# A change to a kernel

A Trainium2 kernel in Tile for eight cores. Each change is traced through the code before it is run; then its result is given, and at the end why.

## The inputs

From the reference program:

~~~python
D_MODEL = 2048
BATCH = 1
SEQ = 256
DEPTH = 2
N_MIXERS = 2
HGRN_EXPAND = 128
HGRN_HEADS = D_MODEL // HGRN_EXPAND
HGRN_F_DIM = HGRN_HEADS * HGRN_EXPAND
HGRN_I_DIM = D_MODEL
HGRN_HEAD_I = HGRN_I_DIM // HGRN_HEADS
CHUNK = 64
CONV_WIDTH = 3
D_FF = 5632
EPS = 1e-6
N_HGRN = (DEPTH + 1) // 2
N_SC = DEPTH // 2
kernel_name = "hgrn2_shortconv_interleaved_trunk"
_drawn_inputs = setup_float32
def setup_float32(seed: int = 0) -> dict:
    key = jax.random.key(0)
    ks = jax.random.split(key, 16)
    f32 = jnp.float32
    def w(k, shape, fan_in):
        return jax.random.normal(k, shape, f32) * (fan_in ** -0.5)
    def gain(k, shape):
        return 1.0 + 0.02 * jax.random.normal(k, shape, f32)
    return {
        "x": jax.random.normal(ks[0], (BATCH, SEQ, D_MODEL), f32),
        "norm_mix": gain(ks[1], (DEPTH, D_MODEL)),
        "norm_ffn": gain(ks[2], (DEPTH, D_MODEL)),
        "hgrn_w_in": w(ks[3], (N_HGRN, D_MODEL, 2 * HGRN_F_DIM + 2 * HGRN_I_DIM), D_MODEL),
        "hgrn_lb_table": 0.1 * jax.random.normal(ks[4], (DEPTH + 1, HGRN_F_DIM), f32),
        "hgrn_out_norm": gain(ks[5], (N_HGRN, HGRN_I_DIM)),
        "hgrn_w_out": w(ks[6], (N_HGRN, HGRN_I_DIM, D_MODEL), HGRN_I_DIM),
        "sc_w_in": w(ks[7], (N_SC, D_MODEL, 3 * D_MODEL), D_MODEL),
        "sc_conv": w(ks[8], (N_SC, CONV_WIDTH, D_MODEL), CONV_WIDTH),
        "sc_w_out": w(ks[9], (N_SC, D_MODEL, D_MODEL), D_MODEL),
        "ffn_w_up": w(ks[10], (DEPTH, D_MODEL, 2 * D_FF), D_MODEL),
        "ffn_conv": w(ks[11], (DEPTH, CONV_WIDTH, 2 * D_FF), CONV_WIDTH),
        "ffn_w_down": w(ks[12], (DEPTH, D_FF, D_MODEL), D_FF),
        "final_norm": gain(ks[13], (D_MODEL,)),
    }
def setup_float32(seed=0):
    import zlib
    import numpy as np
    out = dict(_drawn_inputs(seed))
    spreads = {}
    factors = {'hgrn_lb_table': 7.612, 'hgrn_out_norm': 3.49, 'final_norm': 7.726, 'norm_ffn': 5.137}
    for name, (base, spread) in spreads.items():
        noise = np.random.default_rng([zlib.crc32(name.encode()), seed]).standard_normal(out[name].shape)
        drawn = base * np.exp(spread * noise) if base else spread * noise
        out[name] = __import__('jax').numpy.asarray(drawn.astype(out[name].dtype))
    for name, factor in factors.items():
        out[name] = (out[name] * factor).astype(out[name].dtype)
    return out
def setup_inputs():
    return {k: jnp.asarray(v).astype(jnp.bfloat16) for k, v in setup_float32(0).items()}
~~~

## The kernel

This version passes the check below. Parts that the changes do not touch are left out, as marked.

~~~python
import numpy as np
import ml_dtypes
from concourse import bass, mybir
A = mybir.AluOpType
F = mybir.ActivationFunctionType
X = mybir.AxisListType.X
BF = mybir.dt.bfloat16
F32 = mybir.dt.float32
ALL = ("core_a", "core_b", "hbm")
LEVELS = (64, 32, 16, 8)
EPS = 1e-6
FMIN = 2.0e-9
WARM = 7
DEPTH_Q = 3
def input_shard_spec():
    return {
        "hgrn_lb_table": (None, ALL),
        "hgrn_out_norm": (None, ALL),
        "hgrn_w_out": (None, None, ALL),
        "sc_conv": (None, None, ALL),
        "sc_w_out": (None, None, ALL),
        "norm_ffn": (None, ALL),
        "final_norm": (ALL,),
        "ffn_w_down": (None, ALL, None),
    }
def _constants():
    t = np.arange(128)
    T, U = t[:, None], t[None, :]
    def pre(m):
        return ((T <= U) & (T // m == U // m)).astype(np.float32)
    def suf(m):
        return ((T > U) & (T // m == U // m)).astype(np.float32)
    cols, masks = [], []
    for m in LEVELS:
        right = t[(t // m) % 2 == 1]
        left = t[(t // m) % 2 == 0]
        cols += [pre(m)[:, right], suf(m)[:, left]]
        is_left = ((t // m) % 2 == 0)[:, None]
        masks.append((is_left & (T // (2 * m) == right[None, :] // (2 * m))).astype(np.float32))
    base = np.where((U % 8) >= 4, pre(4), -suf(4))
    cols += [base, pre(128), suf(128)]
    masks.append(((T // 8 == U // 8) & (T <= U)).astype(np.float32))
    c = np.concatenate(cols + masks, axis=1).astype(ml_dtypes.bfloat16)
    return np.eye(128, dtype=np.float32).astype(ml_dtypes.bfloat16), c
def kernel(tc, ins, outs):
    nc = tc.nc
    te, ve, se, ge, sy = nc.tensor, nc.vector, nc.scalar, nc.gpsimd, nc.sync
    ident_np, const_np = _constants()
    ident_d = nc.inline_tensor(ident_np, name="ident_const")
    const_d = nc.inline_tensor(const_np, name="hier_const")
    NCC = const_np.shape[1]
    with (
        tc.sbuf_pool(name="wp", bufs=1) as wp,
        tc.sbuf_pool(name="sb", bufs=1) as sb,
        tc.sbuf_pool(name="ov", bufs=1) as ov,
        tc.psum_pool(name="ps", bufs=1) as pp,
    ):
        def T(shape, dt, name, bufs=1):
            return sb.tile(shape, dt, name=name, tag=name, bufs=bufs)
        def W(shape, name, off):
            return wp.tile(shape, BF, name=name, offset=off)
        cursor = {"e": 0, "l": 0}
        late = {}
        def nbytes(shape, dt):
            n = 4 if dt == F32 else 2
            for d in shape[1:]:
                n *= d
            return (n + 31) // 32 * 32
        def E(shape, dt, name, alias=None):
            off = cursor["e"] if alias is None else late[alias][0]
            if alias is None:
                cursor["e"] += nbytes(shape, dt)
            late[name] = (off,)
            return ov.tile(shape, dt, name=name, offset=off)
        def L(shape, dt, name, bufs=1):
            b = nbytes(shape, dt)
            if ("L", name) not in late:
                late["L", name] = [cursor["l"], 0]
                cursor["l"] += b * bufs
            st = late["L", name]
            off = st[0] + (st[1] % bufs) * b
            st[1] += 1
            return ov.tile(shape, dt, name=f"{name}_{st[1]}", offset=off)
        def acc(name):
            return pp.tile([128, 512], F32, name=name, tag="acc", bufs=6)
        def sm(name, dt=F32):
            return pp.tile([128, 512 if dt == F32 else 1024], dt, name=name, tag="sm", bufs=2)
        recv = {}
        for h in range(2):
            recv["o", h] = T([128, 8, 258], BF, f"rv_o{h}")
            recv["h", h] = T([128, 8, 258], BF, f"rv_h{h}")
            recv["h2", h] = T([128, 8, 258], BF, f"rv_g{h}")
            recv["a2a", h] = T([128, 8, 256], BF, f"rv_a{h}")
        ident = T([128, 128], BF, "ident")
        ident32 = T([128, 128], F32, "ident32")
        cst = E([128, NCC], BF, "cst")
# ... lines 97 to 102 left out
        lv = T([128, 82], F32, "lv")
        hres = T([128, 2, 256], F32, "hres")
        queue = []
        def ld(dst, src):
            i = sy.dma_start(out=dst, in_=src)
            if len(queue) >= 22:
                tc.add_manual_dep(
                    i.ins, queue[-DEPTH_Q].ins.name,
                    mybir.DependencyInfo(mybir.DependencyClass.Sync, mybir.DependencyReason.DATA),
                    reason="keep the load queue short",
                )
            queue.append(i)
        groups = [list(range(8))]
        all_recv = [t[:] for t in recv.values()]
        with tc.manual_schedule(), tc.collective(replica_groups=groups, shared_outs=all_recv, sems=16) as cc:
            slot = [0]
            def send(dst, src, a2a=False):
                s = cc.sems[slot[0]]
                slot[0] += 1
                if a2a:
                    inc = cc.remote_dma_broadcast_einops(dst[:], src[:], remote_sem=s, rearrange="R p S f -> S p R f")
                else:
                    inc = cc.remote_dma_broadcast_einops(dst[:], src[:], remote_sem=s, repeat="R p f -> S p R f")
                cc.wait_inc(s, inc, acquire=[dst[:]])
            xin = E([128, 2, 2048], BF, "xin")
            for c in range(2):
# ... lines 129 to 148 left out
            ld(xo[:], ins["x"][0].rearrange("(h t) f -> t h f", t=128)[:, :, bass.ds(pid * 256, 256)])
            def rows(r0, n, src):
                ge.dma_start(out=lvr[r0:r0 + n, :], in_=src)
            def late_rows(part, gpid):
                if part == 0:
                    rows(0, 2, ins["hgrn_out_norm"][0, :].rearrange("(r p) -> r p", p=128))
# ... lines 155 to 187 left out
            for h in range(2):
                for b in range(4):
                    px = pp.tile([128, 4, 128], BF, name="px", tag="acc", bufs=6)
# ... lines 191 to 208 left out
            def rs_from(ss, name, width=1):
                ms = T([128, width], F32, name + "_ms", 2)
                ve.tensor_scalar(out=ms[:], in0=ss, scalar1=1.0 / 2048, scalar2=EPS, op0=A.mult, op1=A.add)
                r = T([128, width], F32, name + "_rs", 2)
                ge.tensor_tensor(out=r[:], in0=ms[:], in1=mhalf[:, 0:1].to_broadcast([128, width]), op=A.pow)
                return r
            def bcast_rs(col, dst):
                p = sm("pb")
                te.matmul(p[:, 0:128], col.to_broadcast([128, 128]), ident32[:], start=True, stop=True)
                se.activation(out=dst, in_=p[:, 0:128], func=F.Copy)
# ... lines 219 to 283 left out
            NB = 512
# ... lines 285 to 291 left out
            def decay(h):
# ... lines 293 to 311 left out
                else:
                    p2 = sm("psuf")
                    te.matmul(p2[:, 0:256], cst[:, NB + 256:NB + 384], hi[h][:], start=True, stop=False)
                    te.matmul(p2[:, 0:256], cst[:, NB + 256:NB + 384], lo[h][:], start=False, stop=True)
                    se.activation(out=ksuf[:], in_=p2[:, 0:256], func=F.Exp)
            decay(0)
            decay(1)
            pg = [acc("pg0"), acc("pg1")]
            def g_proj(h):
                for j in range(2):
                    for k in range(16):
                        te.matmul(pg[h][:, j * 128:(j + 1) * 128], wparts["g"][:, k, j * 128:(j + 1) * 128],
                                  xT[:, k, h * 128:(h + 1) * 128], start=k == 0, stop=k == 15)
            gr = E([128, 2, 256], F32, "gr", "sq_junk")
            sgg = E([128, 2, 256], BF, "sgg")
            def col(i):
                return lv[:, i:i + 1]
            MK = NB + 384
            qs = [E([128, 4, 2, 64], BF, f"qs{h}") for h in range(2)]
# ... lines 331 to 335 left out
            def mults(h):
                qh = qa[:, :, h * 128:(h + 1) * 128]
                for li, m in enumerate(LEVELS):
                    o = li * 128
                    ve.tensor_tensor(
                        out=qs[h][:, li].rearrange("p h (b m) -> p h b m", m=m),
                        in0=qh.rearrange("p h (b two m) -> p h b two m", two=2, m=m)[:, :, :, 1, :],
                        in1=elv[h][:, :, o:o + 64].rearrange("p h (b m) -> p h b m", m=m), op=A.mult)
                    ve.tensor_tensor(
                        out=ksz[h][:, li].rearrange("p h (b two m) -> p h b two m", two=2, m=m)[:, :, :, 0, :],
                        in0=kk[h][:].rearrange("p h (b two m) -> p h b two m", two=2, m=m)[:, :, :, 0, :],
                        in1=elv[h][:, :, o + 64:o + 128].rearrange("p h (b m) -> p h b m", m=m), op=A.mult)
                ve.tensor_tensor(out=qb[h][:], in0=qh, in1=eq[h][:], op=A.mult)
                ve.tensor_tensor(out=kb[h][:], in0=kk[h][:], in1=ek[h][:], op=A.mult)
                if h == 0:
                    ve.tensor_tensor(out=kw[:], in0=kT[0][:], in1=ksuf[:], op=A.mult)
                else:
                    ve.tensor_tensor(out=qpre[:], in0=qh, in1=epre[:], op=A.mult)
            def amat(h):
                for j in range(2):
                    pa = acc("pa")
                    for li in range(4):
                        te.matmul(pa[:, li * 64:(li + 1) * 64], ksz[h][:, li, j, :], qs[h][:, li, j, :], start=True, stop=True)
                    te.matmul(pa[:, 256:384], kb[h][:, j, :], qb[h][:, j, :], start=True, stop=True)
                    ve.tensor_tensor(out=at[h][:, j, :], in0=pa[:, 0:384], in1=cst[:, MK:MK + 384], op=A.mult)
                if h == 0:
                    pst = sm("pst")
                    for j in range(2):
                        te.matmul(pst[:, j * 128:(j + 1) * 128], kw[:, j * 128:(j + 1) * 128], va[0][:, j * 128:(j + 1) * 128], start=True, stop=True)
                    se.activation(out=sbf[:], in_=pst[:, 0:256].rearrange("p (j v) -> p j v", j=2), func=F.Copy)
            def msg_tile():
                return T([128, 258], BF, "msg", 4)
            def stat(sqt, msg):
                p = sm("pstat")
                for j in range(2):
                    te.matmul(p[:, j:j + 1], sqt[:, j, :], ones[:], start=True, stop=True)
                ve.tensor_copy(out=msg[:, 256:258], in_=p[:, 0:2])
            def omat(h):
                po = acc("po")
                for j in range(2):
                    v_ = va[h][:, j * 128:(j + 1) * 128]
                    oj = po[:, j * 128:(j + 1) * 128]
                    te.matmul(oj, v_, at[h][:, j, 256:384], start=True, stop=False)
                    if h == 1:
                        te.matmul(oj, sbf[:, j, :], qpre[:, j, :], start=False, stop=False)
                    for li, m in enumerate(LEVELS):
                        te.matmul(oj.rearrange("p (b two m) -> p b two m", two=2, m=m)[:, :, 1, :], v_,
                                  at[h][:, j, li * 64:(li + 1) * 64].rearrange("p (b m) -> p b m", m=m),
                                  start=False, stop=li == 3)
                msg = msg_tile()
                sqt = T([128, 2, 128], BF, "sqt", 2)
                pov = po[:, 0:256].rearrange("p (j t) -> p j t", j=2)
                se.activation(out=sqt[:], in_=pov, func=F.Square)
                for j in range(2):
                    ve.scalar_tensor_tensor(out=msg[:, j * 128:(j + 1) * 128], in0=po[:, j * 128:(j + 1) * 128],
                                            scalar=col(j), in1=sgg[:, j, h * 128:(h + 1) * 128], op0=A.mult, op1=A.mult)
                stat(sqt, msg)
                send(recv["o", h], msg)
            def gate(h):
                hs = slice(h * 128, (h + 1) * 128)
                ve.tensor_tensor(out=gr[:, :, hs], in0=pg[h][:, 0:256].rearrange("p (j t) -> p j t", j=2),
                                 in1=rsxB[:, hs].unsqueeze(1).to_broadcast([128, 2, 128]), op=A.mult)
                se.activation(out=sgg[:, :, hs], in_=gr[:, :, hs], func=F.Silu)
            g_proj(0)
            mults(0)
            amat(0)
            gate(0)
            g_proj(1)
            plv = sm("plv", BF)
            te.transpose(plv[:, 0:82], lvr[:, :], ident[0:82, 0:82])
            ve.tensor_copy(out=lv[:], in_=plv[:, 0:82])
            omat(0)
            mults(1)
            amat(1)
            gate(1)
            omat(1)
            us = L([128, 11, 258], F32, "us")
            wrem = L([128, 2048], BF, "wrem")
            act = [L([128, 6, 128], BF, f"act{h}") for h in range(2)]
            us2 = L([128, 2, 258], F32, "us2")
            def late_zeros():
                for h in range(2):
                    ge.memset(act[h][64:128, 5, :], 0.0)
                ge.memset(wrem[64:128, :], 0.0)
                ge.memset(us[:, :, 0:2], 0.0)
                ge.memset(us2[:, :, 0:2], 0.0)
            rsB = {}
            def recv_rs(key, h, want_sq=False):
                st = recv[key, h][:, :, 256:258]
                ss = T([128, 1], F32, "ss", 2)
                ve.tensor_reduce(out=ss[:], in_=st, axis=mybir.AxisListType.XY, op=A.add)
                return rs_from(ss[:], "rs")
            def bcast_new(r):
                t = T([128, 128], F32, "rsBt", 4)
                bcast_rs(r[:, 0:1], t[:])
                return t
            def push_h(h, c0, key):
                hv = hres[:, :, h * 128:(h + 1) * 128]
                sqt = T([128, 2, 128], BF, "sqt", 2)
                se.activation(out=sqt[:], in_=hv, func=F.Square)
                msg = msg_tile()
                for j in range(2):
                    ve.tensor_scalar(out=msg[:, j * 128:(j + 1) * 128], in0=hres[:, j, h * 128:(h + 1) * 128],
                                     scalar1=col(c0 + j), scalar2=None, op0=A.mult)
                def finish():
                    stat(sqt, msg)
                    send(recv[key, h], msg)
                return finish
            def out_proj(wt, key, h, hooks={}):
                p = acc("pout")
                for i in range(32):
                    j, k = divmod(i, 16)
                    if i in hooks:
                        hooks[i]()
                    te.matmul(p[:, j * 128:(j + 1) * 128], wt[:, k, j * 128:(j + 1) * 128],
                              recv[key, h][:, k // 2, (k % 2) * 128:(k % 2) * 128 + 128], start=k == 0, stop=k == 15)
                return p
            def load_up(l):
                wt = W([128, 16, 1472], f"w_up{l}", 47104)
                src = ins["ffn_w_up"][l].rearrange("(k p) n -> p k n", p=128)
                for c0, cn, kk_ in ((0, 256, 4), (256, 448, 2)):
                    for k0 in range(0, 16, kk_):
                        ld(wt[:, k0:k0 + kk_, c0:c0 + cn], src[:, k0:k0 + kk_, bass.ds(pid * 704 + c0, cn)])
                        ld(wt[:, k0:k0 + kk_, 768 + c0:768 + c0 + cn], src[:, k0:k0 + kk_, bass.ds(pid * 704 + 5632 + c0, cn)])
                return wt
            def load_down(l):
                wt = W([128, 5, 2048], f"w_dn{l}", 0)
                src = ins["ffn_w_down"][l]
                for k in range(5):
                    for c in range(2):
                        ld(wt[:, k, c * 1024:(c + 1) * 1024], src[k * 128:(k + 1) * 128, c * 1024:(c + 1) * 1024])
                ld(wrem[0:64, :], src[640:704, :])
                return wt
            def ffn_up_pair(l, wt, h, key, p, rbs):
                cb = 16 + 33 * l
                nb = 2 if p < 5 else 1
                ps = acc("pup")
                offs = (p * 128, 768 + p * 128) if p < 5 else (640,)
                r = recv_rs(key, h) if h not in rbs else None
                for b in range(nb):
                    for k in range(16):
                        te.matmul(ps[:, b * 128:(b + 1) * 128], wt[:, k, offs[b]:offs[b] + 128],
                                  recv[key, h][:, k // 2, (k % 2) * 128:(k % 2) * 128 + 128], start=k == 0, stop=k == 15)
                if r is not None:
                    rbs[h] = bcast_new(r)
                t0 = 2 + h * 128
                ve.tensor_tensor(out=us[:, 2 * p:2 * p + nb, t0:t0 + 128],
                                 in0=ps[:, 0:nb * 128].rearrange("p (b t) -> p b t", b=nb),
                                 in1=rbs[h][:].unsqueeze(1).to_broadcast([128, nb, 128]), op=A.mult)
                c = L([128, 2, 128], F32, "cv", 3)
                taps = []
                for b in range(nb):
                    ix = (cb + 15 * b + p, 5) if p < 5 else (cb + 30, 1)
                    taps.append([col(ix[0] + ix[1] * k) for k in range(3)])
                    se.activation(out=c[:, b, :], in_=us[:, 2 * p + b, t0:t0 + 128], func=F.Copy, scale=taps[b][2])
                def rest():
                    sg = L([128, 128], F32, "sg", 2)
                    rows_ = 128 if p < 5 else 64
                    for b in range(nb):
                        u = us[:, 2 * p + b, :]
                        for d in (1, 2):
                            ve.scalar_tensor_tensor(out=c[:, b, :], in0=u[:, t0 - d:t0 - d + 128], scalar=taps[b][2 - d],
                                                    in1=c[:, b, :], op0=A.mult, op1=A.add)
                        if b == 0:
                            se.activation(out=sg[0:rows_, :], in_=c[0:rows_, 0, :], func=F.Silu)
                    if p < 5:
                        val = c[:, 1, :]
                    else:
                        vr = L([64, 128], F32, "vr", 2)
                        se.activation(out=vr[:], in_=c[64:128, 0, :], func=F.Copy)
                        val = vr[:]
                    ve.tensor_tensor(out=act[h][0:rows_, p, :], in0=sg[0:rows_, :], in1=val, op=A.mult)
                return rest
            def ffn_down(wt, h):
                m = L([128, 8, 256], BF, "am", 2)
                for b in range(4):
                    ps = acc("pdn")
                    for jj in range(4):
                        j = 4 * b + jj
                        for k in range(6):
                            lw = wt[:, k, j * 128:(j + 1) * 128] if k < 5 else wrem[:, j * 128:(j + 1) * 128]
                            te.matmul(ps[:, jj * 128:(jj + 1) * 128], lw, act[h][:, k, :], start=k == 0, stop=k == 5)
                    dst = m[:, 2 * b:2 * b + 2, :]
                    src = ps[:].rearrange("p (s f) -> p s f", s=2)
                    if b % 2 == 0 and h == 1:
                        ve.tensor_copy(out=dst, in_=src)
                    else:
                        se.activation(out=dst, in_=src, func=F.Copy)
                    yield b
                send(recv["a2a", h], m, a2a=True)
            def reduce_a2a(h):
                eng = ge if h == 0 else ve
                r = recv["a2a", h]
                s1 = L([128, 4, 256], BF, "s1", 2)
                s2 = L([128, 2, 256], F32, "s2", 2)
                hv = hres[:, :, h * 128:(h + 1) * 128]
                eng.tensor_tensor(out=s1[:], in0=r[:, 0:4, :], in1=r[:, 4:8, :], op=A.add)
                eng.tensor_tensor(out=s2[:], in0=s1[:, 0:2, :], in1=s1[:, 2:4, :], op=A.add)
                for q in range(2):
                    eng.tensor_tensor(out=hv, in0=hv, in1=s2[:, q, :].rearrange("p (j t) -> p j t", j=2), op=A.add)
            def rem_copy(wt):
                ve.tensor_copy(out=wt[:, :, 704:768], in_=wt[:, :, 1408:1472])
            def add_mix(p, h, rb):
                pv_ = p[:, 0:256].rearrange("p (j t) -> p j t", j=2)
                hv = hres[:, :, h * 128:(h + 1) * 128]
                if rb is not None:
                    tmp = L([128, 2, 128], F32, "mixt", 2)
                    ve.tensor_tensor(out=tmp[:], in0=pv_, in1=rb[:].unsqueeze(1).to_broadcast([128, 2, 128]), op=A.mult)
                    pv_ = tmp[:]
                ve.tensor_tensor(out=hv, in0=hv, in1=pv_, op=A.add)
            wup0 = load_up(0)
            def mixer_out(wt, scaled, c0):
                fin = None
                for h in range(2):
                    r = recv_rs("o", h) if scaled else None
                    box = []
                    hooks = {}
                    if scaled:
                        hooks[20 if h == 0 else 16] = lambda r=r, box=box: box.append(bcast_new(r))
                    if fin is not None:
                        hooks[26] = fin
                    p = out_proj(wt, "o", h, hooks)
                    add_mix(p, h, box[0] if scaled else None)
                    fin = push_h(h, c0, "h")
                fin()
            pxo = sm("pxo", BF)
            for h in range(2):
                for j in range(2):
                    te.transpose(pxo[:, (h * 2 + j) * 128:(h * 2 + j + 1) * 128], xo[:, h, j * 128:(j + 1) * 128], ident[:])
            ve.tensor_copy(out=hres[:].rearrange("p j (h t) -> p h j t", h=2),
                           in_=pxo[:, 0:512].rearrange("p (h j t) -> p h j t", h=2, j=2))
            mixer_out(wout, True, 2)
            late_zeros()
            wdn0 = load_down(0)
            scw = W([128, 16, 768], "w_sc", 20480)
            ssrc = ins["sc_w_in"][0].rearrange("(k p) n -> p k n", p=128)
            for part in (1, 2, 0):
                for k0 in range(0, 16, 4):
                    ld(scw[:, k0:k0 + 4, part * 256:(part + 1) * 256], ssrc[:, k0:k0 + 4, bass.ds(pid * 256 + part * 2048, 256)])
            sco = W([128, 16, 256], "w_sco", 94208)
            for k0 in range(0, 16, 4):
                ld(sco[:, k0:k0 + 4, :], ins["sc_w_out"][0].rearrange("(k p) n -> p k n", p=128)[:, k0:k0 + 4, :])
            def ffn(l, wup, wdn, after_a, last):
                rbs = {}
                pend = []
                def up(h, p):
                    if (h, p) == (0, 2):
                        rem_copy(wup)
                    rest = ffn_up_pair(l, wup, h, "h", p, rbs)
                    flush()
                    pend.append(rest)
                def flush():
                    while pend:
                        pend.pop(0)()
                for p in range(6):
                    up(0, p)
                    if p == 3:
                        rbs[1] = bcast_new(recv_rs("h", 1))
                flush()
                up(1, 0)
                flush()
                for b in ffn_down(wdn, 0):
                    pass
                steps = after_a()
                for p in range(1, 6):
                    up(1, p)
                    if p >= 3:
                        next(steps, None)
                flush()
                for b in ffn_down(wdn, 1):
                    next(steps, None)
                for _ in steps:
                    pass
            def after_a0():
                yield
                reduce_a2a(0)
                fin = push_h(0, 6, "h2")
                yield
                fin()
                yield
            ffn(0, wup0, wdn0, after_a0, False)
            wup1 = load_up(1)
            wdn1 = load_down(1)
            def sc_in(h, key, hooks={}):
                r = recv_rs(key, h)
                rb2 = T([128, 128], F32, "rb2", 2)
                gcs = L([128, 2, 128], F32, "gcs", 2)
                c = L([128, 2, 128], F32, "cvs", 2)
                msg = msg_tile()
                ve.memset(msg[:, 256:258], 0.0)
                t0 = 2 + h * 128
                rb = None
                pa0, pa1, pb0, pb1 = acc("psc"), acc("psc"), acc("psc"), acc("psc")
                ps = {(1, 0): pa0[:, 0:128], (2, 0): pa0[:, 128:256], (1, 1): pa1[:, 0:128], (2, 1): pa1[:, 128:256],
                      (0, 0): pb0[:, 0:128], (0, 1): pb1[:, 0:128]}
                for part, j in ((1, 0), (2, 0), (1, 1), (2, 1), (0, 0), (0, 1)):
                    js = slice(j * 128, (j + 1) * 128)
                    if (part, j) in hooks:
                        hooks[part, j]()
                    for k in range(16):
                        te.matmul(ps[part, j], scw[:, k, part * 256 + j * 128:part * 256 + (j + 1) * 128],
                                  recv[key, h][:, k // 2, (k % 2) * 128:(k % 2) * 128 + 128], start=k == 0, stop=k == 15)
                    if part == 2 and rb is None:
                        rb = bcast_new(r)
                        ve.tensor_tensor(out=rb2[:], in0=rb[:], in1=rb[:], op=A.mult)
                    if part == 2:
                        u = us2[:, j, :]
                        w = [col(10 + 2 * k + j) for k in range(3)]
                        ve.tensor_tensor(out=gcs[:, j, :], in0=ps[1, j], in1=rb2[:], op=A.mult)
                        ve.tensor_tensor(out=u[:, t0:t0 + 128], in0=gcs[:, j, :], in1=ps[2, j], op=A.mult)
                        se.activation(out=c[:, j, :], in_=u[:, t0:t0 + 128], func=F.Copy, scale=w[2])
                        for d in (1, 2):
                            ve.scalar_tensor_tensor(out=c[:, j, :], in0=u[:, t0 - d:t0 - d + 128], scalar=w[2 - d],
                                                    in1=c[:, j, :], op0=A.mult, op1=A.add)
                        ve.tensor_tensor(out=c[:, j, :], in0=c[:, j, :], in1=rb[:], op=A.mult)
                    if part == 0:
                        ve.tensor_tensor(out=msg[:, js], in0=c[:, j, :], in1=ps[0, j], op=A.mult)
                send(recv["o", h], msg)
            box = []
            def red_b():
                reduce_a2a(1)
                box.append(push_h(1, 6, "h2"))
            sc_in(0, "h2", {(1, 1): red_b, (0, 1): lambda: box[0]()})
            sc_in(1, "h2")
            mixer_out(sco, False, 4)
            def final_push(h):
                hv = hres[:, :, h * 128:(h + 1) * 128]
                sqt = T([128, 2, 128], BF, "sqt", 2)
                se.activation(out=sqt[:], in_=hv, func=F.Square)
                fo = L([128, 2, 128], BF, "fo", 2)
                for j in range(2):
                    ve.tensor_scalar(out=fo[:, j, :], in0=hres[:, j, h * 128:(h + 1) * 128],
                                     scalar1=col(8 + j), scalar2=None, op0=A.mult)
                pt = sm("pt", BF)
                for j in range(2):
                    te.transpose(pt[:, j * 128:(j + 1) * 128], fo[:, j, :], ident[:])
                msg = msg_tile()
                ve.tensor_copy(out=msg[:, 0:256], in_=pt[:, 0:256])
                stat(sqt, msg)
                send(recv["h2", h], msg)
            def final_out(h):
                r = recv_rs("h2", h)
                ot = L([128, 8, 256], BF, "ot", 2)
                for q in range(4):
                    sl = slice(2 * q, 2 * q + 2)
                    src = recv["h2", h][:, sl, 0:256]
                    if q % 2 == 0:
                        ve.tensor_scalar(out=ot[:, sl, :], in0=src, scalar1=r[:, 0:1], scalar2=None, op0=A.mult)
                    else:
                        se.activation(out=ot[:, sl, :], in_=src, func=F.Copy, scale=r[:, 0:1])
                    eng = sy if q % 2 == 0 else se
                    eng.dma_start(out=outs[0][0, h * 128:(h + 1) * 128, q * 512:(q + 1) * 512],
                                  in_=ot[:, sl, :].rearrange("p r f -> p (r f)"))
            def after_a1():
                yield
                reduce_a2a(0)
                yield
                final_push(0)
                yield
                yield
                yield
                final_out(0)
                yield
            ffn(1, wup1, wdn1, after_a1, True)
            reduce_a2a(1)
            final_push(1)
            final_out(1)
~~~

## The check

Each version is built for the chip and then run in the instruction-level simulator with its race detector on. The run must end, and the outputs must be finite and agree with the reference within bounds. A version can fail by a data race, a semaphore race, a deadlock, NaN or inf, wrong values, a read of memory that it has not written, or a refusal by the build. The simulator fills memory that was never written with NaN and refuses most reads of bytes that still belong to an earlier tile. Tile gives a tile its slot at its first write; tiles of one tag take their slots in the order in which the code first writes them, while other ready work may be reordered; a deadlock over slots is found when the kernel is built.

## Change 1, to the kernel above

~~~diff
--- before.py
+++ after.py
@@ -11,7 +11,7 @@
 EPS = 1e-6
 FMIN = 2.0e-9
 WARM = 7
-DEPTH_Q = 3
+DEPTH_Q = 5
 def input_shard_spec():
     return {
         "hgrn_lb_table": (None, ALL),
@@ -453,7 +453,7 @@
             def load_up(l):
                 wt = W([128, 16, 1472], f"w_up{l}", 47104)
                 src = ins["ffn_w_up"][l].rearrange("(k p) n -> p k n", p=128)
-                for c0, cn, kk_ in ((0, 256, 4), (256, 448, 2)):
+                for c0, cn, kk_ in ((0, 256, 2), (256, 448, 1)):
                     for k0 in range(0, 16, kk_):
                         ld(wt[:, k0:k0 + kk_, c0:c0 + cn], src[:, k0:k0 + kk_, bass.ds(pid * 704 + c0, cn)])
                         ld(wt[:, k0:k0 + kk_, 768 + c0:768 + c0 + cn], src[:, k0:k0 + kk_, bass.ds(pid * 704 + 5632 + c0, cn)])
@@ -462,67 +462,101 @@
                 wt = W([128, 5, 2048], f"w_dn{l}", 0)
                 src = ins["ffn_w_down"][l]
                 for k in range(5):
-                    for c in range(2):
-                        ld(wt[:, k, c * 1024:(c + 1) * 1024], src[k * 128:(k + 1) * 128, c * 1024:(c + 1) * 1024])
-                ld(wrem[0:64, :], src[640:704, :])
+                    for c in range(4):
+                        ld(wt[:, k, c * 512:(c + 1) * 512], src[k * 128:(k + 1) * 128, c * 512:(c + 1) * 512])
+                for c in range(2):
+                    ld(wrem[0:64, c * 1024:(c + 1) * 1024], src[640:704, c * 1024:(c + 1) * 1024])
                 return wt
-            def ffn_up_pair(l, wt, h, key, p, rbs):
+            def ffn_up_pair(l, wt, h, key, p, rbs, split=False, flush=None):
                 cb = 16 + 33 * l
                 nb = 2 if p < 5 else 1
-                ps = acc("pup")
                 offs = (p * 128, 768 + p * 128) if p < 5 else (640,)
                 r = recv_rs(key, h) if h not in rbs else None
-                for b in range(nb):
+                t0 = 2 + h * 128
+                c = L([128, 2, 128], F32, "cv", 3)
+                ix = [(cb + 15 * b + p, 5) if p < 5 else (cb + 30, 1) for b in range(nb)]
+                taps = [[col(i0 + st * k) for k in range(3)] for i0, st in ix]
+                rows_ = 128 if p < 5 else 64
+                sg = []
+                def mms(dst, b):
                     for k in range(16):
-                        te.matmul(ps[:, b * 128:(b + 1) * 128], wt[:, k, offs[b]:offs[b] + 128],
+                        te.matmul(dst, wt[:, k, offs[b]:offs[b] + 128],
                                   recv[key, h][:, k // 2, (k % 2) * 128:(k % 2) * 128 + 128], start=k == 0, stop=k == 15)
-                if r is not None:
-                    rbs[h] = bcast_new(r)
-                t0 = 2 + h * 128
-                ve.tensor_tensor(out=us[:, 2 * p:2 * p + nb, t0:t0 + 128],
-                                 in0=ps[:, 0:nb * 128].rearrange("p (b t) -> p b t", b=nb),
-                                 in1=rbs[h][:].unsqueeze(1).to_broadcast([128, nb, 128]), op=A.mult)
-                c = L([128, 2, 128], F32, "cv", 3)
-                taps = []
-                for b in range(nb):
-                    ix = (cb + 15 * b + p, 5) if p < 5 else (cb + 30, 1)
-                    taps.append([col(ix[0] + ix[1] * k) for k in range(3)])
-                    se.activation(out=c[:, b, :], in_=us[:, 2 * p + b, t0:t0 + 128], func=F.Copy, scale=taps[b][2])
-                def rest():
-                    sg = L([128, 128], F32, "sg", 2)
-                    rows_ = 128 if p < 5 else 64
-                    for b in range(nb):
-                        u = us[:, 2 * p + b, :]
-                        for d in (1, 2):
-                            ve.scalar_tensor_tensor(out=c[:, b, :], in0=u[:, t0 - d:t0 - d + 128], scalar=taps[b][2 - d],
-                                                    in1=c[:, b, :], op0=A.mult, op1=A.add)
-                        if b == 0:
-                            se.activation(out=sg[0:rows_, :], in_=c[0:rows_, 0, :], func=F.Silu)
+                def conv(b, first=True):
+                    u = us[:, 2 * p + b, :]
+                    for d in (0, 1, 2) if first else (1, 2):
+                        src = u[:, t0 - d:t0 - d + 128]
+                        if d == 0:
+                            ve.tensor_scalar(out=c[:, b, :], in0=src, scalar1=taps[b][2], scalar2=None, op0=A.mult)
+                        else:
+                            ve.scalar_tensor_tensor(out=c[:, b, :], in0=src, scalar=taps[b][2 - d], in1=c[:, b, :], op0=A.mult, op1=A.add)
+                    if b == 0:
+                        sg.append(L([128, 128], F32, "sg", 2))
+                        se.activation(out=sg[0][0:rows_, :], in_=c[0:rows_, 0, :], func=F.Silu)
+                def product():
                     if p < 5:
                         val = c[:, 1, :]
                     else:
                         vr = L([64, 128], F32, "vr", 2)
                         se.activation(out=vr[:], in_=c[64:128, 0, :], func=F.Copy)
                         val = vr[:]
-                    ve.tensor_tensor(out=act[h][0:rows_, p, :], in0=sg[0:rows_, :], in1=val, op=A.mult)
+                    ve.tensor_tensor(out=act[h][0:rows_, p, :], in0=sg[0][0:rows_, :], in1=val, op=A.mult)
+                if split:
+                    for b in range(nb):
+                        ps = acc("pup")
+                        mms(ps[:, 0:128], b)
+                        ve.tensor_tensor(out=us[:, 2 * p + b, t0:t0 + 128], in0=ps[:, 0:128], in1=rbs[h][:], op=A.mult)
+                        if b == 0:
+                            flush()
+                        conv(b)
+                    product()
+                    return None
+                ps = acc("pup")
+                for b in range(nb):
+                    mms(ps[:, b * 128:(b + 1) * 128], b)
+                if r is not None:
+                    rbs[h] = bcast_new(r)
+                ve.tensor_tensor(out=us[:, 2 * p:2 * p + nb, t0:t0 + 128],
+                                 in0=ps[:, 0:nb * 128].rearrange("p (b t) -> p b t", b=nb),
+                                 in1=rbs[h][:].unsqueeze(1).to_broadcast([128, nb, 128]), op=A.mult)
+                for b in range(nb):
+                    se.activation(out=c[:, b, :], in_=us[:, 2 * p + b, t0:t0 + 128], func=F.Copy, scale=taps[b][2])
+                def rest():
+                    for b in range(nb):
+                        conv(b, False)
+                    product()
                 return rest
-            def ffn_down(wt, h):
+            def ffn_down(wt, h, stagger=False):
                 m = L([128, 8, 256], BF, "am", 2)
+                korder = (0, 1, 2, 5, 3, 4)
+                banks = [acc("pdn") for _ in range(4)]
+                def mm(b, jj, k):
+                    j = 4 * b + jj
+                    lw = wt[:, k, j * 128:(j + 1) * 128] if k < 5 else wrem[:, j * 128:(j + 1) * 128]
+                    te.matmul(banks[b][:, jj * 128:(jj + 1) * 128], lw, act[h][:, k, :], start=k == 0, stop=k == 4)
+                if stagger:
+                    for ks in (korder[:5], korder[5:]):
+                        for b in range(4):
+                            for k in ks:
+                                mm(b, 0, k)
                 for b in range(4):
-                    ps = acc("pdn")
-                    for jj in range(4):
-                        j = 4 * b + jj
-                        for k in range(6):
-                            lw = wt[:, k, j * 128:(j + 1) * 128] if k < 5 else wrem[:, j * 128:(j + 1) * 128]
-                            te.matmul(ps[:, jj * 128:(jj + 1) * 128], lw, act[h][:, k, :], start=k == 0, stop=k == 5)
+                    for jj in range(1 if stagger else 0, 4):
+                        for k in korder:
+                            mm(b, jj, k)
                     dst = m[:, 2 * b:2 * b + 2, :]
-                    src = ps[:].rearrange("p (s f) -> p s f", s=2)
+                    src = banks[b][:].rearrange("p (s f) -> p s f", s=2)
                     if b % 2 == 0 and h == 1:
                         ve.tensor_copy(out=dst, in_=src)
                     else:
                         se.activation(out=dst, in_=src, func=F.Copy)
                     yield b
                 send(recv["a2a", h], m, a2a=True)
+            def reduce_pe(h):
+                p = acc("pred")
+                for q in range(8):
+                    te.matmul(p[:, 0:256], ident[:], recv["a2a", h][:, q, :], start=q == 0, stop=q == 7)
+                hv = hres[:, :, h * 128:(h + 1) * 128]
+                ve.tensor_tensor(out=hv, in0=hv, in1=p[:, 0:256].rearrange("p (j t) -> p j t", j=2), op=A.add)
             def reduce_a2a(h):
                 eng = ge if h == 0 else ve
                 r = recv["a2a", h]
@@ -546,72 +580,67 @@
             wup0 = load_up(0)
             def mixer_out(wt, scaled, c0):
                 fin = None
+                r = [recv_rs("o", 0) if scaled else None, None]
                 for h in range(2):
-                    r = recv_rs("o", h) if scaled else None
                     box = []
                     hooks = {}
                     if scaled:
-                        hooks[20 if h == 0 else 16] = lambda r=r, box=box: box.append(bcast_new(r))
+                        hooks[20 if h == 0 else 16] = lambda h=h, box=box: box.append(bcast_new(r[h]))
                     if fin is not None:
                         hooks[26] = fin
                     p = out_proj(wt, "o", h, hooks)
+                    if scaled and h == 0:
+                        r[1] = recv_rs("o", 1)
                     add_mix(p, h, box[0] if scaled else None)
                     fin = push_h(h, c0, "h")
                 fin()
-            pxo = sm("pxo", BF)
-            for h in range(2):
-                for j in range(2):
-                    te.transpose(pxo[:, (h * 2 + j) * 128:(h * 2 + j + 1) * 128], xo[:, h, j * 128:(j + 1) * 128], ident[:])
-            ve.tensor_copy(out=hres[:].rearrange("p j (h t) -> p h j t", h=2),
-                           in_=pxo[:, 0:512].rearrange("p (h j t) -> p h j t", h=2, j=2))
             mixer_out(wout, True, 2)
             late_zeros()
             wdn0 = load_down(0)
             scw = W([128, 16, 768], "w_sc", 20480)
             ssrc = ins["sc_w_in"][0].rearrange("(k p) n -> p k n", p=128)
             for part in (1, 2, 0):
-                for k0 in range(0, 16, 4):
-                    ld(scw[:, k0:k0 + 4, part * 256:(part + 1) * 256], ssrc[:, k0:k0 + 4, bass.ds(pid * 256 + part * 2048, 256)])
+                for k0 in range(0, 16, 2):
+                    ld(scw[:, k0:k0 + 2, part * 256:(part + 1) * 256], ssrc[:, k0:k0 + 2, bass.ds(pid * 256 + part * 2048, 256)])
             sco = W([128, 16, 256], "w_sco", 94208)
-            for k0 in range(0, 16, 4):
-                ld(sco[:, k0:k0 + 4, :], ins["sc_w_out"][0].rearrange("(k p) n -> p k n", p=128)[:, k0:k0 + 4, :])
+            for k0 in range(0, 16, 2):
+                ld(sco[:, k0:k0 + 2, :], ins["sc_w_out"][0].rearrange("(k p) n -> p k n", p=128)[:, k0:k0 + 2, :])
             def ffn(l, wup, wdn, after_a, last):
                 rbs = {}
                 pend = []
-                def up(h, p):
+                def up(h, p, split=False):
                     if (h, p) == (0, 2):
                         rem_copy(wup)
-                    rest = ffn_up_pair(l, wup, h, "h", p, rbs)
+                    rest = ffn_up_pair(l, wup, h, "h", p, rbs, split, flush)
                     flush()
-                    pend.append(rest)
+                    if rest is not None:
+                        pend.append(rest)
                 def flush():
                     while pend:
                         pend.pop(0)()
-                for p in range(6):
+                up(0, 0)
+                r1 = recv_rs("h", 1)
+                for p in (1, 2, 5, 3):
                     up(0, p)
-                    if p == 3:
-                        rbs[1] = bcast_new(recv_rs("h", 1))
+                    if p == 5:
+                        rbs[1] = bcast_new(r1)
+                up(0, 4)
                 flush()
                 up(1, 0)
                 flush()
                 for b in ffn_down(wdn, 0):
                     pass
+                reduce_a2a(0)
                 steps = after_a()
-                for p in range(1, 6):
+                for p in (1, 2, 5, 3):
                     up(1, p)
-                    if p >= 3:
-                        next(steps, None)
-                flush()
-                for b in ffn_down(wdn, 1):
+                up(1, 4, True)
+                for b in ffn_down(wdn, 1, True):
                     next(steps, None)
                 for _ in steps:
                     pass
             def after_a0():
-                yield
-                reduce_a2a(0)
-                fin = push_h(0, 6, "h2")
-                yield
-                fin()
+                push_h(0, 6, "h2")()
                 yield
             ffn(0, wup0, wdn0, after_a0, False)
             wup1 = load_up(1)
@@ -638,6 +667,8 @@
                     if part == 2 and rb is None:
                         rb = bcast_new(r)
                         ve.tensor_tensor(out=rb2[:], in0=rb[:], in1=rb[:], op=A.mult)
+                        if "post20" in hooks:
+                            hooks["post20"]()
                     if part == 2:
                         u = us2[:, j, :]
                         w = [col(10 + 2 * k + j) for k in range(3)]
@@ -653,9 +684,9 @@
                 send(recv["o", h], msg)
             box = []
             def red_b():
-                reduce_a2a(1)
+                reduce_pe(1)
                 box.append(push_h(1, 6, "h2"))
-            sc_in(0, "h2", {(1, 1): red_b, (0, 1): lambda: box[0]()})
+            sc_in(0, "h2", {"post20": red_b, (0, 0): lambda: box[0]()})
             sc_in(1, "h2")
             mixer_out(sco, False, 4)
             def final_push(h):
@@ -687,16 +718,12 @@
                     eng.dma_start(out=outs[0][0, h * 128:(h + 1) * 128, q * 512:(q + 1) * 512],
                                   in_=ot[:, sl, :].rearrange("p r f -> p (r f)"))
             def after_a1():
-                yield
-                reduce_a2a(0)
-                yield
                 final_push(0)
-                yield
                 yield
                 yield
                 final_out(0)
                 yield
             ffn(1, wup1, wdn1, after_a1, True)
-            reduce_a2a(1)
+            reduce_pe(1)
             final_push(1)
             final_out(1)
~~~

### Trace

1. The diff, hunk by hunk.
- `DEPTH_Q = 5`: a load waits on the fifth load back in `queue`.
- `load_up`, `load_down`, `scw`, `sco`: the same bytes in smaller DMAs (row groups 2 and 1, column chunks of 512, `wrem` in two halves).
- `ffn_up_pair`: adds `split` and `flush`; new `mms`, `conv`, `product`; the names `cv`, `sg`, `vr` and the tag `acc` remain.
- `ffn_down`: four `acc` banks taken together, `korder = (0, 1, 2, 5, 3, 4)`, `stop=k == 4`, optional `stagger`.
- `reduce_pe`: eight identity matmuls over `recv["a2a", h]`, then an add into `hres`.
- `mixer_out`: `recv_rs("o", 1)` moves into the first half, after its `out_proj` and before its `add_mix`. Below it, the block with `pxo = sm("pxo", BF)`, four transposes of `xo` and a `ve.tensor_copy` into `hres` is removed.
- `ffn`: order 0, 1, 2, 5, 3, 4; `r1` taken early; `reduce_a2a(0)` moved out of the `after_a` generators.
- `sc_in`: hook `"post20"`; `red_b` uses `reduce_pe(1)`; the finish hook moves to `(0, 0)`.
- `after_a1` and the tail: `final_push(0)` first, `reduce_pe(1)` at the end.

2. Loads. First trip of `load_up`: `wt[:, 0:2, 0:256]` and `wt[:, 0:2, 768:1024]`. Middle trip: `wt[:, 7:8, 256:704]` and `wt[:, 7:8, 1024:1472]`. Last: `wt[:, 15:16, ...]`. Together they cover 0:704 and 768:1472 of all 16 rows, as before. In `load_down`, 4 × 512 = 2048 columns and 2 × 1024 for `wrem` cover everything. `queue[-DEPTH_Q]` is reached only with at least 22 entries, so index -5 exists, and the edge points backwards. Coverage is unchanged.

3. Order of p against `rem_copy`. Pair 5 reads columns 640:768, of which 704:768 come only from `ve.tensor_copy(out=wt[:, :, 704:768], ...)`. `up` calls it at `(0, 2)`, and the loop is (1, 2, 5, 3), so the copy precedes the read. Pair 4 reads 512:640 and 1280:1408, both loaded. For h = 1 the copy was made long before.

4. Are the PSUM groups of `ffn_down` sound? Each group runs k = 0, 1, 2, 5, 3, 4, with `start=k == 0` on its first matmul and `stop=k == 4` on its last. In the staggered form, bank 0, column group 0 takes 0, 1, 2, 5, 3, then banks 1 to 3 take the same, then each takes k = 4. One group is open per bank. The Trainium skill's PSUM page says a first matmul clears written bits over its whole bank, so only a second open group in that bank would be hurt. Groups jj = 1 to 3 start after jj = 0 has received k = 4. The clear leaves data alone.

5. `acc` has 6 slots. `ffn_down` holds 4, and the pair tiles before it are evacuated by vector multiplies that need nothing from `ffn_down`. `sc_in` holds pa0, pa1, pb0, pb1, with `pred` first written after pa0: at most 5 live. `pred` is read by its own add. No slot cycle appears.

6. `ffn_up_pair` with `split`. It is called only as `up(1, 4, True)`; `rbs[1]` was set at p == 5 of the first half, so `rbs[h][:]` exists. In trip b = 0, `flush()` runs the rest of (1, 3), then `conv(0)` writes `c[:, 0, :]` by d = 0 before d = 1, 2 read it; `sg[0]` is written there. Trip b = 1 writes `c[:, 1, :]`, and `product` reads both. It returns None, and `if rest is not None` guards the append. In the unsplit form two activations write c, and `conv(b, False)` does d = 1, 2. Tap indices equal the old ones. Pair 4 writes `act[1][:, 4, :]` before k = 4 of the staggered matmuls.

7. `recv_rs` moved earlier. `r[1] = recv_rs("o", 1)` puts a vector wait before `add_mix(0)`. The message for `"o", 1` was sent by `omat(1)`, which needs no `hres`, so no cycle closes. `r1 = recv_rs("h", 1)` waits on the message that the final `fin()` of `mixer_out` sends, earlier in program order. `rs` and `ss` have two slots and two live values at most. The lambda binds `h=h`, and `r[1]` is filled before hook 16 of h = 1.

8. Hooks and generators. In `sc_in`, `post20` fires once, in trip (2, 0), when `rb is None`; it fills `box`, and `(0, 0)` comes two trips later, so `box[0]` exists. `after_a0` makes one push and one yield. `after_a1` pushes at bank 0 and puts `final_out(0)` at bank 3. `reduce_a2a(0)` precedes both pushes. `reduce_pe` has bf16 operands in SBUF and output [128, 256], within one bank; its vector add takes one PSUM input. Legal.

9. Removed block. Which line now gives `hres` its first value? `hres = T([128, 2, 256], F32, "hres")` only declares it. The printed writers in the earlier version are the removed `ve.tensor_copy(out=hres[:]...)`, `add_mix`, and `reduce_a2a`; the change adds `reduce_pe`. Apart from the removed copy, all are of the form `out=hv, in0=hv`. No hunk between the constants and `load_up` adds a transpose of `xo`, and no added line names `xo` or `pxo`. `xo` is still loaded by `ld(xo[:], ...)`, with no printed reader left.

10. Following the first use. `mixer_out(wout, True, 2)`, h = 0: `p = out_proj(...)`, then `add_mix(p, 0, box[0])` issues `ve.tensor_tensor(out=hv, in0=hv, in1=pv_, op=A.add)` with `hv = hres[:, :, 0:128]`. That is the first printed access to `hres`, and it reads 256 fp32 values per partition. The slot comes at the first write, and the first write is this same instruction, whose read needs the old contents. Nothing printed has written them.

11. Could an unseen line have written `hres`? Lines 129-148, 155-187, 191-208, 219-283, 285-291, 293-311 and 331-335 are left out, but no hunk touches them. In the passing kernel the removed copy filled all of `hres` (2 × 256 columns), so an earlier fill would have been redundant there. The verdict leans on the printed lines. An unseen fill with anything but the transposed `xo` would give wrong values instead.

12. Had the read been allowed, the simulator's NaN would show only afterwards. The read of unwritten bytes is met first.

13. Weighing. Loads, PSUM groups, slots, hooks and the reordered receives closed by the lines named. The one fault is the deletion of the initial write of `hres` with its read left in `add_mix`; it depends on no schedule. The forecast is that the version fails by a read of never-written memory at the first `add_mix`, with NaN as the second possibility.

Verdict before the run: it reads memory that it has not written, or goes out of bounds (chance of passing: 4 in 100).

### Result

The version read memory that it had not written, or went out of bounds.

~~~text
concourse.bass_interp.WorkerFailure: Worker process crashed during simulation: 1 (exit code 1), 2 (exit code 1), 3 (exit code 1), 4 (exit code 1), 5 (exit code 1), 6 (exit code 1), 8 (exit code 1)
Worker 1 raised RuntimeError: Attempt to read data for sbuf tensor hres_124 (id: 24) accessed memory that's uninitialized
(The other workers' errors are in this exception's `raised`, and on stderr.)
~~~

## Trying a fix

Steps 9 and 10 found it: `hres_124` in worker 1's message is the tile `hres`, read by the first `add_mix`. A repair can fill all 2 × 256 columns from `xo` before `mixer_out(wout, True, 2)`; the deleted block's old place does so.

~~~diff
--- before.py
+++ after.py
@@ -595,4 +595,10 @@
                     fin = push_h(h, c0, "h")
                 fin()
+            pxo = sm("pxo", BF)
+            for h in range(2):
+                for j in range(2):
+                    te.transpose(pxo[:, (h * 2 + j) * 128:(h * 2 + j + 1) * 128], xo[:, h, j * 128:(j + 1) * 128], ident[:])
+            ve.tensor_copy(out=hres[:].rearrange("p j (h t) -> p h j t", h=2),
+                           in_=pxo[:, 0:512].rearrange("p (h j t) -> p h j t", h=2, j=2))
             mixer_out(wout, True, 2)
             late_zeros()
~~~

Four transposes and one copy write every column of `hres` before the first `add_mix`. `pxo` takes one of the two `sm` slots and its copy frees it, as in the passing kernel. The sixteen sends still match `sems=16`, and `acc` needs at most five slots in `sc_in`. What remains is a fault that the early stop hid, in the staggered matmuls, the reordered receives or `reduce_pe`; none shows in the printed lines. Chance of passing: 88 in 100.

The patched version passed the check.

The run confirms that filling `hres` from `xo` ahead of `mixer_out` cures the fault, and it showed no second fault; the patched version was not run on a chip. The try's "read by the first `add_mix`" is inferred from the printed lines, since the message names no reader. The patch gives up only the deletion. For the data, any point after the load of `xo` and before that `add_mix` would do. No run tested each of the other hunks by itself.

## Why change 1 failed

The stated check decides the case: an in-place add's read of memory that was never written is refused, and a declaration such as `hres = T(...)` writes nothing. Before the change, the one `ve.tensor_copy` over all of `hres` protected every later in-place add.

A chip would be harmed too, by the code: the residual would start from whatever the SBUF bytes held, and `xo` would never enter it. That was not run.

The trace in hindsight. The forecast was right. Steps 9 and 10 decided it. Step 12's order is borne out, the refusal coming before any NaN was reported. The result settles step 11's doubt over unseen lines: none fills `hres` before the read. Step 11 rested on left-out lines and said so. The patched version's pass agrees with the trace in finding the loads, PSUM groups, slots and hooks sound.

Step 8 is false in two counts, neither of which touches the verdict. In `sc_in` the trips after (2, 0) are (1, 1), (2, 1) and (0, 0), so (0, 0) comes three trips later, not two; `box[0]` still exists by then. In `after_a1` two yields stand between `final_push(0)` and `final_out(0)`, so with the push at bank 0 the third `next` runs `final_out(0)` at bank 2, not bank 3.

To carry over. When a change deletes or moves a block, list each buffer it was the first to write and check that some write of the bytes read, the moved one or another, still precedes the first read, above all where that read is an in-place add such as `out=hv, in0=hv`.
